# One trunk layer: four-branch mixer, cross-attention and gated convolutional FFN

A Trainium2 kernel in Tile, and a series of changes to it. Each change is traced through the code, then its result is given.

The kernel runs one layer over 256 tokens: four mixing branches, their gated merge, cross-attention and a feed-forward block, with a layer norm after each residual. Weight units arrive on the sync queue in three `raw` buffers, and `prep_one` splits each half unit into an F32R part and a remainder, `wh` and `wl`, held in two four-slot pools or, for halves in `spill`, in the 32-slot `g` pool. `chunk_tm`, `chunk_fm` and `skewed` take the halves in the fixed order of `_unit_list` and accumulate three partial products per half in PSUM. The branches, the norms and the attention are generators in `active`, which `step()` resumes after every half and which use the four `sd` banks. Under `tc.manual_schedule()` the order of the code sets each engine's order, tile dependencies supply the semaphores, and flags such as `fin` hold a generator until its input exists.

## The inputs

The reference program's inputs, by name, type and shape:

~~~text
x: float32 [1, 256, 2048]
mem: float32 [1, 256, 2048]
w_in: float32 [1, 2048, 13080]
nsa_cmp_pos: float32 [1, 2, 32, 64]
nsa_cmp_w: float32 [1, 2, 32, 64, 64]
hgrn_lb_logits: float32 [1, 512]
hgrn_norm_g: float32 [1, 512]
pool_w: float32 [1, 4, 128, 128]
pool_scale: float32 [1, 512]
sg_ln_g: float32 [1, 512]
sg_ln_b: float32 [1, 512]
sg_w: float32 [1, 4, 128, 128]
sg_b: float32 [1, 4, 128]
w_branch: float32 [1, 4, 512, 2048]
w_mix_out: float32 [1, 2048, 2048]
ln_mix_g: float32 [1, 2048]
ln_mix_b: float32 [1, 2048]
mem_ln_g: float32 [2048]
mem_ln_b: float32 [2048]
xattn_q: float32 [1, 2048, 512]
xattn_k: float32 [1, 2048, 512]
xattn_v: float32 [1, 2048, 512]
xattn_o: float32 [1, 512, 2048]
ln_x_g: float32 [1, 2048]
ln_x_b: float32 [1, 2048]
ffn_in: float32 [1, 2048, 11264]
ffn_conv_w: float32 [1, 3, 5632]
ffn_conv_b: float32 [1, 5632]
ffn_out: float32 [1, 5632, 2048]
ln_ffn_g: float32 [1, 2048]
ln_ffn_b: float32 [1, 2048]
~~~

## The kernel

This version passes the check below. Parts that the changes do not touch are left out, as marked.

~~~python
from contextlib import ExitStack
import numpy as np
import concourse.bass as bass
import concourse.tile as tile
from concourse import mybir
from concourse._compat import with_exitstack
F32 = mybir.dt.float32
F32R = mybir.dt.float32r
AF = mybir.ActivationFunctionType
ALU = mybir.AluOpType
AX = mybir.AxisListType
P = 128
T = 256
D = 2048
FF = 5632
EPS = 1e-5
ALPHA = 2.0 ** 0.25
NEG = -1e32
C_ID = 0
C_D0 = 128
C_D1 = 256
C_DC = 512
C_RM = 544
C_EPS = 545
C_MEMG = 546
C_MEMB = 562
C_MIXG = 578
C_MIXB = 594
C_LXG = 610
C_LXB = 626
C_PSC = 642
C_CW = 646
C_CB = 778
C_POS = 822
C_SEL = 886
C_END = 1014
def PLAN(v0):
    t = [3, 5, 7, 9] + [11, 12] + [13, 13, 14, 15, 15, 15] + [16, 16, 17, 17, 17, 17]
    return {v0 + i: v0 + a for i, a in enumerate(t)}
def PLAN2(v0):
    t = [15, 15, 15, 15, 15, 15, 17, 17, 18, 19, 20, 21]
    return {v0 + 6 + i: v0 + a for i, a in enumerate(t)}
FS = 6
WAIT2 = (5, 5)
LEVELS = (64, 32, 16, 8, 4, 2, 1)
CH_F, CH_Q, CH_I, CH_G = "hf", "hq", "hi", "hg"
@with_exitstack
def trunk_kernel(ctx: ExitStack, tc: tile.TileContext, A, out: bass.AP):
    nc = tc.nc
    ctx.enter_context(tc.manual_schedule())
    p_raw = ctx.enter_context(tc.tile_pool(name="raw", bufs=3))
    p_wh = ctx.enter_context(tc.tile_pool(name="wh", bufs=4))
    p_wl = ctx.enter_context(tc.tile_pool(name="wl", bufs=4))
    p_g = ctx.enter_context(tc.tile_pool(name="g", bufs=32))
    p_h = ctx.enter_context(tc.tile_pool(name="h", bufs=8))
    p_c = ctx.enter_context(tc.tile_pool(name="c", bufs=1))
    p_s = ctx.enter_context(tc.tile_pool(name="s", bufs=8))
    p_mm = ctx.enter_context(tc.tile_pool(name="mm", bufs=4, space=bass.MemoryType.PSUM))
    p_sd = ctx.enter_context(tc.tile_pool(name="sd", bufs=4, space=bass.MemoryType.PSUM))
    uid = [0]
    def nm(s):
        uid[0] += 1
        return f"{s}_{uid[0]}"
    def g_tile(shape, dt=F32, s="g"):
        return p_g.tile(shape, dt, tag="g", name=nm(s))
    def h_tile(shape, dt=F32, s="h"):
        return p_h.tile(shape, dt, tag="h", name=nm(s))
    def s_tile(n, s="s"):
        return p_s.tile([P, n], F32, tag=f"s{n}", name=nm(s))
    def mm_ps(s="mm"):
        return p_mm.tile([P, 512], F32, tag="mm", name=nm(s))
    def sd_ps(s="sd"):
        return p_sd.tile([P, 512], F32, tag="sd", name=nm(s))
    def rf(ap):
        return ap.bitcast(F32)
    V, S, G, PE = nc.vector, nc.scalar, nc.gpsimd, nc.tensor
    def split(h_out, l_out, src):
        S.copy(h_out, src)
        V.tensor_sub(l_out, src, rf(h_out))
# ... lines 80 to 84 left out
    XT = []
    def issue_x(k0, n):
        r = xraw[k0 // 4]
        nc.sync.dma_start(r[:, k0 % 4:k0 % 4 + n, :], A["xT"][:, k0:k0 + n, :])
    def issue_dma():
# ... lines 90 to 95 left out
        r = p_raw.tile([P, 4, n], F32, tag="raw", name=nm("raw"))
        rr = r.rearrange("p a n -> p (a n)")
        if u == 0:
            issue_x(0, 1)
            for q in range(4):
                nc.sync.dma_start(rr[:, q * n:(q + 1) * n], src[:, q * n:(q + 1) * n])
                if q < 3:
                    issue_x(q + 1, 1)
        else:
            if u < 4:
                issue_x(4 * u, 4)
            nc.sync.dma_start(rr, src)
        raws[u] = r
        st["dma"] += 1
    deep = 290
    spill = {i for i in range(8, deep) if i % 3 == 2}
    plan, plan2 = {}, {}
    def prep_one():
        i = st["prep"]
        u, hh = divmod(i, 2)
        if u >= len(units):
            return
        while st["dma"] <= u:
            issue_dma()
        n = units[u][1]
        r = raws[u]
        if i in spill:
            wh, wl = g_tile([P, 2, n], F32R, s="wh"), g_tile([P, 2, n], F32R, s="wl")
        else:
            wh = p_wh.tile([P, 2, n], F32R, tag="wh", name=nm("wh"))
            wl = p_wl.tile([P, 2, n], F32R, tag="wl", name=nm("wl"))
        if i < 8:
            x2 = g_tile([P, 2, 2, T], F32R, s="xT")
            XT.append(x2)
            step_ = 1 if i < 2 else 2
            for q in range(0, 2, step_):
                split(x2[:, q:q + step_, 0, :], x2[:, q:q + step_, 1, :], xraw[u][:, 2 * hh + q:2 * hh + q + step_, :])
                split(wh[:, q:q + step_, :], wl[:, q:q + step_, :], r[:, 2 * hh + q:2 * hh + q + step_, :])
        else:
            split(wh, wl, r[:, 2 * hh:2 * hh + 2, :])
        preps[i] = (wh, wl)
        st["prep"] += 1
        if hh == 1:
            del raws[u]
            issue_dma()
    cur = [0]
    def next_half(ahead=None):
        i = cur[0]
        cur[0] += 1
        if ahead is None:
            ahead = 4 if 8 <= i < deep - 4 else 2
        prep_to(plan.get(i, i + ahead))
        return preps.pop(i)
    def prep_to(i):
        while st["prep"] <= min(i, 2 * len(units) - 1):
            prep_one()
    active = []
    def step():
        for gen in list(active):
            try:
                next(gen)
            except StopIteration:
                active.remove(gen)
    def drain():
        while active:
            step()
    def tm_half(ps, X, hb, nk, w, t):
        wh, wl = w
        n = wh.shape[2]
        for j in range(2):
            first = hb == 0 and j == 0
            last = hb == nk // 2 - 1 and j == 1
            xh = X[hb][:, j, 0, t * P:(t + 1) * P]
            xl = X[hb][:, j, 1, t * P:(t + 1) * P]
            PE.matmul(ps[:, :n], xh, wh[:, j, :], start=first, stop=False)
            PE.matmul(ps[:, :n], xh, wl[:, j, :], start=False, stop=False)
            PE.matmul(ps[:, :n], xl, wh[:, j, :], start=False, stop=last)
    def skewed(parts, evac, keep=None):
        base = cur[0]
        ws = []
        for t in range(2):
            ps = keep[t] if keep else None
            for k, (X, hb, nk, ev) in enumerate(parts):
                if t == 0:
                    ws.append(next_half())
                if ps is None:
                    ps = mm_ps()
                tm_half(ps, X, hb, nk, ws[k], t)
                if ev is not None:
                    evac(ps, ev, t)
                    ps = None
                if t == 1:
                    prep_to(plan2.get(base + k, base + len(parts) + k))
                step()
    def chunk_tm(X, nk, evac):
        ps = [mm_ps(), mm_ps()]
        for hb in range(nk // 2):
            w = next_half()
            for t in range(2):
                tm_half(ps[t], X, hb, nk, w, t)
            if hb == nk // 2 - 1:
                evac(ps)
            step()
    def chunk_fm(X, nk, evac, alloc=None):
        ps = [(alloc or mm_ps)() for _ in range(4)]
        for hb in range(nk // 2):
            wh, wl = next_half()
            for c in range(4):
                for j in range(2):
                    first = hb == 0 and j == 0
                    last = hb == nk // 2 - 1 and j == 1
                    x2 = X[hb][:, j, :, :].rearrange("p a t -> p (a t)")
                    if first:
                        PE.matmul(ps[c], wh[:, j, c * P:(c + 1) * P], x2, start=True, stop=False)
                    PE.matmul(ps[c][:, :T], wl[:, j, c * P:(c + 1) * P], X[hb][:, j, 0, :], start=False, stop=False)
                    if not first:
                        PE.matmul(ps[c], wh[:, j, c * P:(c + 1) * P], x2, start=False, stop=last)
            if hb == nk // 2 - 1:
                evac(ps)
            step()
    def fm_sum(dst, ps, scale=1.0, shape=None):
        tmp = h_tile([P, T], s="fmt")
        S.activation(tmp, ps[:, T:], AF.Copy, scale=scale)
        src, t2 = ps[:, :T], tmp[:, :]
        if shape is not None:
            src, t2 = shape(src), shape(t2)
        V.scalar_tensor_tensor(dst, src, scale, t2, op0=ALU.mult, op1=ALU.add)
    cst = p_c.tile([P, C_END], F32, tag="cst", name="cst")
    ident = cst[:, C_ID:C_ID + P]
    eps = cst[:, C_EPS:C_EPS + 1]
    def consts():
        while st["dma"] < 4:
            yield
        nc.sync.dma_start(cst, A["cst"])
    def load(name, shape, s, pool=g_tile):
        t_ = pool(shape, s=s)
        G.dma_start(t_, A[name])
        return t_
    def load_row(name, n, s, pool=h_tile):
        t_ = pool([P, n], s=s)
        G.dma_start(t_, A[name].partition_broadcast(P))
        return t_
    BR = {}
    def br_alloc(n):
        BR[n] = [g_tile([P, 2, 2, T], F32R, s=f"br{n}") for _ in range(2)]
    done = set()
    hg = {}
    def hg_f(ps):
        fs = g_tile([P, 2, 512], s="hgf")
        for t in range(2):
            S.activation(fs[:, t, :], ps[t], AF.Sigmoid)
        hg["f"] = fs
# ... lines 248 to 255 left out
    def hg_i(ps):
        iv = g_tile([P, 2, 512], s="hgi")
        for t in range(2):
            S.copy(iv[:, t, :], ps[t])
        hg["i"] = iv
    def hg_g(ps):
        sg = g_tile([P, 2, 512], s="hgs")
        ng = load_row("norm_g", 512, "ng")
        for t in range(2):
            S.activation(sg[:, t, :], ps[t], AF.Silu)
            V.tensor_mul(sg[:, t, :], sg[:, t, :], ng)
        hg["sg"] = sg
    def hgrn():
        while st["dma"] < 5:
            yield
        lg = h_tile([P, 512], s="lg")
        nc.sync.dma_start(lg, A["lb_logits"].partition_broadcast(P))
        lbt = h_tile([P, 512], s="lb")
        oml = h_tile([P, 512], s="oml")
        hgm_raw = g_tile([P, 1024], s="hgmr")
        nc.sync.dma_start(hgm_raw, A["hgM"][:, 0:1024])
        hgm_raw2 = h_tile([P, 512], s="hgmr2")
        nc.sync.dma_start(hgm_raw2, A["hgM"][:, 640:1152])
        yield
        V.tensor_sub(lbt, lg, lg)
        S.activation(lbt, lbt, AF.Exp)
        yield
        V.reciprocal(oml, lbt)
        yield
        V.tensor_mul(lbt, lbt, oml)
        V.tensor_sub(lbt, lbt, lbt)
        V.tensor_scalar(oml, lbt, -1.0, 1.0, op0=ALU.mult, op1=ALU.add)
        hgm = g_tile([P, 1024], F32R, s="hgm")
        G.tensor_copy(hgm, hgm_raw)
        hgm2 = h_tile([P, 512], F32R, s="hgm2")
        G.tensor_copy(hgm2, hgm_raw2)
        hmask = load("hgmask", [P, 8, P], "hmask")
        yield
        while "f" not in hg:
            yield
        fs = hg["f"]
        lf = g_tile([P, 2, 512], s="lf")
        for t in range(2):
            f = fs[:, t, :]
            V.tensor_mul(f, f, oml)
            V.tensor_add(f, f, lbt)
            V.tensor_scalar(f, f, 1e-6, None, op0=ALU.max)
            S.activation(lf[:, t, :], f, AF.Ln)
            V.tensor_scalar(f, f, -1.0, 1.0, op0=ALU.mult, op1=ALU.add)
            yield
        lh = g_tile([P, 2, 512], F32R, s="lh")
        ll = g_tile([P, 2, 512], F32R, s="ll")
        for t in range(2):
            split(lh[:, t, :], ll[:, t, :], lf[:, t, :])
            yield
        while "q_ok" not in hg:
            yield
        qk = hg["qk"]
        for t in range(2):
            pt = sd_ps()
            for h in range(4):
                PE.transpose(pt[:, h * P:(h + 1) * P], fs[:, t, h * P:(h + 1) * P], ident)
            S.copy(qk[t][:, :, 0, :], pt.rearrange("p (h t) -> p h t", h=4))
            yield
        at = {}
        xs = {}
        def stage_a(h, t):
            x = g_tile([P, 8, P], s="X")
            for q in range(2):
                pe = sd_ps()
                for k, w in enumerate((lh, ll)):
                    c0 = t * P + q * 512
                    lhsT = w[:, t, h * P:(h + 1) * P]
                    rhs = hgm[:, c0:c0 + 512] if c0 + 512 <= 1024 else hgm2
                    PE.matmul(pe, lhsT, rhs, start=k == 0, stop=k == 1)
                S.activation(x[:, 4 * q:4 * q + 4, :], pe.rearrange("p (l t) -> p l t", l=4), AF.Exp)
            b = qk[t][:, h, :, :]
            ci, l0 = (0, 1) if t == 0 else (7, 0)
            V.tensor_mul(x[:, ci, :], x[:, ci, :], b[:, t, :])
            for n, m in enumerate(LEVELS):
                v = bass.AP(tensor=b.tensor, offset=b.offset, ap=[list(b.ap[0]), [2 * m, P // (2 * m)], [P + m, 2], [1, m]])
                xv = x[:, l0 + n, :].rearrange("p (b two m) -> p b two m", two=2, m=m)
                V.tensor_tensor(xv, xv, v, op=ALU.mult)
            xs[h, t] = (x, ci, l0)
        def stage_b(h, t):
            x, ci, l0 = xs[h, t]
            pm = g_tile([P, 8, P], s="Pm")
            for q in range(2):
                pp = sd_ps()
                for r in range(4):
                    n = 4 * q + r
                    o = pp[:, r * P:(r + 1) * P]
                    if n < 7:
                        PE.matmul(o, x[:, l0 + n, :], x[:, l0 + n, :], start=True, stop=True)
                    else:
                        PE.matmul(o, qk[t][:, h, 0, :], qk[t][:, h, 1, :], start=True, stop=True)
                V.tensor_mul(pm[:, 4 * q:4 * q + 4, :], pp.rearrange("p (l t) -> p l t", l=4), hmask[:, 4 * q:4 * q + 4, :])
            a = h_tile([P, 3, P], s="At") if t == 0 else at[h]
            at[h] = a
            V.tensor_reduce(out=a[:, t, :], in_=pm.rearrange("p l t -> p t l"), axis=AX.X, op=ALU.add)
            if t == 1:
                x0, c0, _ = xs[h, 0]
                pc = sd_ps()
                PE.matmul(pc[:, :P], x0[:, c0, :], x[:, ci, :], start=True, stop=True)
                S.copy(a[:, 2, :], pc[:, :P])
                del xs[h, 0], xs[h, 1]
# ... lines 362 to 366 left out
        hss = s_tile(8, "hss")
        def stage_c(h):
            a = at[h]
            po = sd_ps()
            hs = slice(h * P, (h + 1) * P)
            PE.matmul(po[:, :P], a[:, 0, :], iv[:, 0, hs], start=True, stop=True)
            PE.matmul(po[:, P:2 * P], a[:, 2, :], iv[:, 0, hs], start=True, stop=False)
            PE.matmul(po[:, P:2 * P], a[:, 1, :], iv[:, 1, hs], start=False, stop=True)
            S.copy(on[:, :, hs], po[:, :2 * P].rearrange("p (t c) -> p t c", t=2))
            sq = h_tile([P, 2, P], s="sq")
            for t in range(2):
                S.activation(sq[:, t, :], on[:, t, hs], AF.Square, accum_out=hss[:, 2 * h + t:2 * h + t + 1])
        its = [(h, t) for h in range(4) for t in range(2)]
        for n, (h, t) in enumerate(its):
            stage_a(h, t)
            yield
            stage_b(h, t)
            if n >= 3 and t == 1:
                stage_c(h - 1)
        yield
        yield
        stage_c(3)
        yield
        br_alloc(1)
        hr = s_tile(8, "hr")
        V.tensor_scalar(hr, hss, 1.0 / P, EPS, op0=ALU.mult, op1=ALU.add)
        S.activation(hr, hr, AF.Sqrt)
        V.reciprocal(hr, hr)
# ... lines 395 to 399 left out
        for t in range(2):
            pt = sd_ps()
            for h in range(4):
                PE.transpose(pt[:, h * P:(h + 1) * P], on[:, t, h * P:(h + 1) * P], ident)
            for q in range(2):
                o = BR[1][q]
                split(o[:, :, 0, t * P:(t + 1) * P], o[:, :, 1, t * P:(t + 1) * P],
                      pt[:, q * 256:(q + 1) * 256].rearrange("p (j t) -> p j t", j=2))
            yield
# ... lines 409 to 423 left out
    def ns_q(ps):
        qt = g_tile([P, 4, T], s="nq")
        for j in range(4):
            fm_sum(qt[:, j, :], ps[j], scale=0.125)
        ns["q"] = qt
# ... lines 429 to 439 left out
    def nsa_pre():
# ... lines 441 to 445 left out
        ns["kcb"] = p_c.tile([P, 2, 16], F32, tag="kcb", name="kcb")
        G.memset(ns["kcb"], 0.0)
        yield
    def nsa():
# ... lines 450 to 531 left out
        def stage_s(j, t):
            n = P * (t + 1)
            dd = cst[:, C_D0:C_D0 + P] if t == 0 else cst[:, C_D1:C_D1 + T]
            sp = g_tile([P, 4, n], s="S")
            mx = s_tile(4, "mx")
            sm = s_tile(4, "sm4")
            lhsT = qt[:, j, t * P:(t + 1) * P]
            for b in range(2 - (t == 0)):
                ps = sd_ps()
                if t == 0:
                    PE.matmul(ps, lhsT, kbv[:, :, 0:P], start=True, stop=True)
                    for g in range(2):
                        V.scalar_tensor_tensor(sp[:, g::2, :], dd.unsqueeze(1).to_broadcast([P, 2, P]), 2.0 ** -(4 * g + j + 1),
                                               ps.rearrange("p (b g s) -> p b g s", b=2, g=2)[:, :, g, :], op0=ALU.mult, op1=ALU.add)
                else:
                    PE.matmul(ps, lhsT, kb[:, b, :, :].rearrange("p g s -> p (g s)"), start=True, stop=True)
                    for g in range(2):
                        V.scalar_tensor_tensor(sp[:, 2 * b + g, :], dd, 2.0 ** -(4 * g + j + 1), ps[:, g * T:(g + 1) * T], op0=ALU.mult, op1=ALU.add)
            V.tensor_reduce(out=mx, in_=sp, axis=AX.X, op=ALU.max, negate=True)
            for n_ in range(4):
                S.activation(sp[:, n_, :], sp[:, n_, :], AF.Exp, bias=mx[:, n_:n_ + 1], accum_out=sm[:, n_:n_ + 1])
            V.reciprocal(sm, sm)
            c0 = 24 * t + 6 * j + 2
            V.tensor_mul(sm, sm, gs[:, c0:c0 + 4])
            for n_ in range(4):
                V.tensor_scalar(sp[:, n_, :], sp[:, n_, :], sm[:, n_:n_ + 1], None, op0=ALU.mult)
            pr[j, t] = sp
        pts = {}
        def stage_t(j, t):
            sp = pr.pop((j, t))
            pt_s = g_tile([P, t + 1, 4, P], s="PT")
            for k in range(t + 1):
                pt = sd_ps()
                for n_ in range(4):
                    PE.transpose(pt[:, n_ * P:(n_ + 1) * P], sp[:, n_, k * P:(k + 1) * P], ident)
                if k == 0:
                    S.copy(pt_s[:, k, :, :], pt.rearrange("p (n t) -> p n t", n=4))
                else:
                    V.tensor_copy(pt_s[:, k, :, :], pt.rearrange("p (n t) -> p n t", n=4))
            pts[j, t] = pt_s
        def stage_o(j, t):
            pt_s = pts.pop((j, t))
            po = sd_ps()
            k_ = 0
            tot = 4 * (t + 1) + 1
            for k in range(t + 1):
                for n_ in range(4):
                    b, g = divmod(n_, 2)
                    PE.matmul(po[:, :P], vp[:, k, b, g, :], pt_s[:, k, n_, :], start=k_ == 0, stop=False)
                    k_ += 1
            PE.matmul(po[:, :P], vcb[:, j, :], pcts[t], start=False, stop=True)
            o = BR[0][j // 2]
            split(o[:, j % 2, 0, t * P:(t + 1) * P], o[:, j % 2, 1, t * P:(t + 1) * P], po[:, :P])
        its = [(j, t) for t in range(2) for j in range(4)]
        for n in range(len(its) + 3):
            if n >= 3:
                stage_o(*its[n - 3])
            if 2 <= n < len(its) + 2:
                stage_t(*its[n - 2])
            yield
            if n < len(its):
                stage_s(*its[n])
            yield
        done.add(0)
    pl = {}
    def pl_c(ps):
        c = g_tile([P, 2, 512], s="plc")
        for t in range(2):
            S.copy(c[:, t, :], ps[t])
        pl["c"] = c
    def pool_mix():
        bands = []
        for i in range(2):
            b = g_tile([P, 2, 384], s="band")
            G.dma_start(b, A["band"][:, 2 * i:2 * i + 2, :])
            bands.append(b)
        pw = load("pool_w", [P, 4, P], "pw", pool=h_tile)
        while "c" not in pl or 0 not in done:
            yield
        c = pl["c"]
        br_alloc(2)
        yield
        for g in range(4):
            b = bands[g // 2][:, g % 2, :]
            pp = sd_ps()
            gs_ = slice(g * P, (g + 1) * P)
            PE.matmul(pp[:, :T], c[:, 0, gs_], b[:, 0:T], start=True, stop=False)
            PE.matmul(pp[:, P:T], c[:, 1, gs_], b[:, T:T + P], start=False, stop=True)
            pt = h_tile([P, T], s="plp")
            S.copy(pt, pp[:, :T])
            yield
            py = sd_ps()
            PE.matmul(py[:, :T], pw[:, g, :], pt, start=True, stop=True)
            y = h_tile([P, T], s="ply")
            V.tensor_scalar(y, py[:, :T], cst[:, C_PSC + g:C_PSC + g + 1], None, op0=ALU.mult)
            o = BR[2][g // 2]
            split(o[:, g % 2, 0, :], o[:, g % 2, 1, :], y)
            yield
        done.add(2)
    sgs = {}
    def sg_v(ps):
        v = g_tile([P, 2, 512], s="sgv")
        for t in range(2):
            S.activation(v[:, t, :], ps[t], AF.Gelu_apprx_tanh)
        sgs["v"] = v
    def sg_u(ps):
        u = g_tile([P, 4, T], s="sgu")
        for c in range(4):
            fm_sum(u[:, c, :], ps[c])
        S.activation(u, u, AF.Gelu_apprx_tanh)
        sgs["u"] = u
    def sgu():
# ... lines 644 to 670 left out
        for t in range(2):
# ... lines 672 to 680 left out
            yield
        done.add(3)
    active.append(consts())
    active.append(hgrn())
    chunk_tm(XT, 16, hg_f)
    chunk_fm(XT, 16, hg_q)
    chunk_tm(XT, 16, hg_i)
    active.append(nsa_pre())
    chunk_tm(XT, 16, hg_g)
    chunk_fm(XT, 16, ns_kv)
    active.append(nsa())
    chunk_tm(XT, 16, ns_v)
    chunk_fm(XT, 16, ns_q)
    chunk_tm(XT, 16, sg_v)
    active.append(sgu())
    chunk_fm(XT, 16, sg_u)
    active.append(pool_mix())
    chunk_tm(XT, 16, pl_c)
    MT = []
    def to_fm(tm, dst):
        for t in range(2):
            pt = sd_ps()
            for k in range(4):
                PE.transpose(pt[:, k * P:(k + 1) * P], tm[:, t, k * P:(k + 1) * P], ident)
            for q in range(2):
                o = dst[q]
                split(o[:, :, 0, t * P:(t + 1) * P], o[:, :, 1, t * P:(t + 1) * P],
                      pt[:, q * 256:(q + 1) * 256].rearrange("p (j t) -> p j t", j=2))
            yield
    def merge(dc, m, k, n):
        sig = g_tile([P, 2, 512], s="sig")
        def ev_gate(ps):
            for t in range(2):
                S.activation(sig[:, t, :], ps[t], AF.Sigmoid)
        def ev_y(ps):
            for t in range(2):
                if k == 0:
                    V.tensor_mul(m[:, t, :], ps[t], sig[:, t, :])
                else:
                    V.tensor_mul(sig[:, t, :], ps[t], sig[:, t, :])
                    V.tensor_add(m[:, t, :], m[:, t, :], sig[:, t, :])
        chunk_tm(XT, 16, ev_gate)
        while n not in done:
            step()
        chunk_tm(BR[n], 4, ev_y)
    for dc in range(4):
        m = g_tile([P, 2, 512], s="m")
        for k, n in enumerate((1, 0, 2, 3)):
            merge(dc, m, k, n)
        dst = [g_tile([P, 2, 2, T], F32R, s="mT") for _ in range(2)]
        MT += dst
        active.append(to_fm(m, dst))
    drain()
    def ln_stats(stt, t):
        mv = s_tile(2, "mv")
        V.bn_aggr(mv, stt[:, t, :, :].rearrange("p a b -> p (a b)"))
        rs = s_tile(1, "rs")
        S.activation(rs, mv[:, 1:2], AF.Sqrt, bias=eps)
        V.reciprocal(rs, rs)
        nmr = s_tile(1, "nmr")
        V.tensor_scalar(nmr, mv[:, 0:1], rs, -1.0, op0=ALU.mult, op1=ALU.mult)
        return rs, nmr, mv
    def fm_ln(z, stt, cg, cb, dst):
        for t in range(2):
            rs, nmr, _ = ln_stats(stt, t)
            S.activation(z[0][:, t, :], z[0][:, t, :], AF.Identity, bias=nmr, scale=rs)
            yield
            for n in range(4):
                if n < 3:
                    S.activation(z[n + 1][:, t, :], z[n + 1][:, t, :], AF.Identity, bias=nmr, scale=rs)
                pt = sd_ps()
                for k in range(4):
# ... lines 753 to 755 left out
                yield
    def tm_ln(z, stt, t, cg, cb, dst, wait):
        rs, nmr, _ = ln_stats(stt, t)
        def norm(n):
            zz = z[n][:, t, :]
            S.activation(zz, zz, AF.Identity, bias=nmr, scale=rs)
        norm(0)
        for _ in range(wait):
            yield
        for n in range(4):
            if n < 3:
                norm(n + 1)
            pt = sd_ps()
            for k in range(4):
                PE.transpose(pt[:, k * P:(k + 1) * P], z[n][:, t, k * P:(k + 1) * P], ident)
            affine_split(pt, n, t, cg, cb, dst)
            yield
    def affine_split(pt, n, t, cg, cb, dst):
        full = h_tile([P, 4, P], s="lnf")
        for k in range(4):
            c = 4 * n + k
            S.activation(full[:, k, :], pt[:, k * P:(k + 1) * P], AF.Identity, bias=cst[:, cb + c:cb + c + 1], scale=cst[:, cg + c:cg + c + 1])
        for q in range(2):
            o = dst[2 * n + q]
            split(o[:, :, 0, t * P:(t + 1) * P], o[:, :, 1, t * P:(t + 1) * P], full[:, 2 * q:2 * q + 2, :])
    def tm_affine(z, i):
        gg, bb = load_gain(i)
        yield
        for t in range(2):
            for n in range(4):
                h, r = divmod(n, 2)
                zz = z[n][:, t, :]
                G.tensor_mul(zz, zz, gg[h][:, 512 * r:512 * r + 512])
                G.tensor_add(zz, zz, bb[h][:, 512 * r:512 * r + 512])
                yield
    def load_gain(i):
        res = []
        for k in range(2):
            row = []
            for h in range(2):
                t_ = g_tile([P, 1024], s="gain")
                G.dma_start(t_, A["lnv"][2 * i + k, 1024 * h:1024 * h + 1024].partition_broadcast(P))
                row.append(t_)
            res.append(row)
        return res
    def new_x(k, s):
        return [g_tile([P, 2, 2, T], F32R, s=s) for _ in range(k)]
    MEMT = []
    def mem_gen():
# ... lines 805 to 813 left out
        for n in range(4):
            for t in range(2):
                V.bn_stats(stv[:, t, n, :], mt[n][:, t, :])
            yield
        MEMT.extend(new_x(8, "memT"))
        yield from fm_ln(mt, stv, C_MEMG, C_MEMB, MEMT)
    def residual(z, stv, done_t):
        def ev(ps, n, t):
            V.scalar_tensor_tensor(z[n][:, t, :], z[n][:, t, :], ALPHA, ps, op0=ALU.mult, op1=ALU.add)
            V.bn_stats(stv[:, t, n, :], z[n][:, t, :])
            if n == 3:
                done_t(t)
        return ev
    def residual_chunks(X, nk, z, stv, done_t, skew=4):
        ev = residual(z, stv, done_t)
        nh = nk // 2
        todo = [(n, hb) for n in range(4) for hb in range(nh)]
        ps = None
        for n, hb in todo[:-skew]:
            if hb == 0:
                ps = [mm_ps(), mm_ps()]
            w = next_half()
            for t in range(2):
                tm_half(ps[t], X, hb, nk, w, t)
            if hb == nh - 1:
                for t in range(2):
                    ev(ps[t], n, t)
                ps = None
            step()
        skewed([(X, hb, nk, n if hb == nh - 1 else None) for n, hb in todo[-skew:]], ev, ps)
    def new_stats():
        stt = s_tile(48, "stt")
        return stt.rearrange("p (t n s) -> p t n s", t=2, n=4)
    z = []
    for n in range(4):
        t_ = g_tile([P, 2, 512], s="xr")
        G.dma_start(t_, A["xr"][n])
        z.append(t_)
    active.append(mem_gen())
    stv = new_stats()
    X1 = []
    def ln1(t):
        if t == 0:
            X1.extend(new_x(8, "x1T"))
        active.append(tm_ln(z, stv, t, C_MIXG, C_MIXB, X1, (5, 5)[t]))
    residual_chunks(MT, 16, z, stv, ln1)
    kt = g_tile([P, 4, T], s="kT")
    qx = g_tile([P, 4, T], s="qxT")
    def ev_to(dst):
        def ev(ps):
            for h in range(4):
                fm_sum(dst[:, h, :], ps[h])
        return ev
    def v_half(lo, hi):
        for hb in range(lo, hi):
            w = next_half()
            for t in range(2):
                tm_half(psv[t], MEMT, hb, 16, w, t)
            if hb == 7:
                vx = g_tile([P, 2, 512], s="vx")
                for t in range(2):
                    S.copy(vx[:, t, :], psv[t])
                va["v"] = vx
            step()
    chunk_fm(MEMT, 16, ev_to(kt))
    psv = [sd_ps(), sd_ps()]
    v_half(0, 4)
    drain()
    active.append(tm_affine(z, 0))
    chunk_fm(X1, 16, ev_to(qx))
    va = {}
    OX = new_x(2, "oxT")
    xscale = 128.0 ** -0.5
    def xattn():
        pps = []
        for t in range(2):
            pr = g_tile([P, 4, T], s="xP")
            mx = s_tile(4, "mx")
            sm = s_tile(4, "sm4")
            for q in range(2):
                sp = sd_ps()
                for r in range(2):
                    h = 2 * q + r
                    PE.matmul(sp[:, r * T:(r + 1) * T], qx[:, h, t * P:(t + 1) * P], kt[:, h, :], start=True, stop=True)
                V.tensor_reduce(out=mx[:, 2 * q:2 * q + 2], in_=sp.rearrange("p (r m) -> p r m", r=2), axis=AX.X, op=ALU.max)
                V.tensor_scalar(mx[:, 2 * q:2 * q + 2], mx[:, 2 * q:2 * q + 2], -xscale, None, op0=ALU.mult)
                for r in range(2):
                    h = 2 * q + r
                    S.activation(pr[:, h, :], sp[:, r * T:(r + 1) * T], AF.Exp, bias=mx[:, h:h + 1], scale=xscale, accum_out=sm[:, h:h + 1])
            V.reciprocal(sm, sm)
            for h in range(4):
                V.tensor_scalar(pr[:, h, :], pr[:, h, :], sm[:, h:h + 1], None, op0=ALU.mult)
            pps.append(pr)
            yield
        pvs = []
        for t in range(2):
            pr = pps[t]
            pt_s = g_tile([P, 2, 4, P], s="xPT")
            for k in range(2):
                pt = sd_ps()
                for h in range(4):
                    PE.transpose(pt[:, h * P:(h + 1) * P], pr[:, h, k * P:(k + 1) * P], ident)
                S.copy(pt_s[:, k, :, :], pt.rearrange("p (h t) -> p h t", h=4))
            pvs.append(pt_s)
            yield
        while "v" not in va:
            yield
        vx = va["v"]
        for t in range(2):
            po = sd_ps()
            for h in range(4):
                for k in range(2):
                    PE.matmul(po[:, h * P:(h + 1) * P], vx[:, k, h * P:(h + 1) * P], pvs[t][:, k, h, :], start=k == 0, stop=k == 1)
            for q in range(2):
                o = OX[q]
                split(o[:, :, 0, t * P:(t + 1) * P], o[:, :, 1, t * P:(t + 1) * P],
                      po[:, q * 256:(q + 1) * 256].rearrange("p (j t) -> p j t", j=2))
            yield
    v0 = cur[0]
    o0, f0 = v0 + 4, v0 + 12
    spill.update([o0 + 1, o0 + 3, o0 + 5, o0 + 6, o0 + 7, f0, f0 + 1])
    plan.update(PLAN(v0))
    plan2.update(PLAN2(v0))
    active.append(xattn())
    v_half(4, 8)
    stv2 = new_stats()
    drain()
    X2 = []
    def ln2(t):
        if t == 0:
            X2.extend(new_x(8, "x2T"))
        active.append(tm_ln(z, stv2, t, C_LXG, C_LXB, X2, WAIT2[t]))
    residual_chunks(OX, 4, z, stv2, ln2, skew=6)
    UT = {}
    def ffn_gate(ps, c, gall):
        for k in range(4):
            f = 4 * c + k
            gt = h_tile([P, T + 2], s="gt")
            G.memset(gt[:, 0:2], 0.0)
            fm_sum(gt[:, 2:], ps[k])
            yield
            ac = h_tile([P, T], s="ac")
            cw = C_CW + 3 * f
            V.tensor_scalar(ac, gt[:, 0:T], cst[:, cw:cw + 1], cst[:, C_CB + f:C_CB + f + 1], op0=ALU.mult, op1=ALU.add)
            V.scalar_tensor_tensor(ac, gt[:, 1:T + 1], cst[:, cw + 1:cw + 2], ac, op0=ALU.mult, op1=ALU.add)
            V.scalar_tensor_tensor(ac, gt[:, 2:T + 2], cst[:, cw + 2:cw + 3], ac, op0=ALU.mult, op1=ALU.add)
            S.activation(gall[:, k, :], ac, AF.Silu)
            yield
    def ffn_up(ps, c, gall):
        for k in range(4):
            f = 4 * c + k
            u = h_tile([P, T], s="uf")
            fm_sum(u, ps[k])
            yield
            V.tensor_mul(u, u, gall[:, k, :])
            o = ut(f)
            split(o[:, f % 2, 0, :], o[:, f % 2, 1, :], u)
            yield
    def ut(f):
        if f // 2 not in UT:
            UT[f // 2] = g_tile([P, 2, 2, T], F32R, s="uT")
        return UT[f // 2]
    def ffn(c):
        gall = g_tile([P, 4, T], s="gall")
        chunk_fm(X2, 16, lambda ps: active.append(ffn_gate(ps, c, gall)))
        chunk_fm(X2, 16, lambda ps: active.append(ffn_up(ps, c, gall)), alloc=sd_ps)
    def up_first(up, gall):
        ps = [mm_ps(), mm_ps()]
        skewed([(X2, hb, 16, None) for hb in range(FS)], None, ps)
        for hb in range(FS, 8):
            w = next_half()
            for t in range(2):
                tm_half(ps[t], X2, hb, 16, w, t)
                if hb == 7:
                    S.copy(up[:, t, :], ps[t])
            step()
        def rest():
            yield
            for k in range(4):
                pt = mm_ps()
                for t in range(2):
                    PE.transpose(pt[:, t * P:(t + 1) * P], up[:, t, k * P:(k + 1) * P], ident)
                S.copy(upT[:, k, :], pt[:, :T])
                yield
            while not fin:
                yield
            for k in range(4):
                V.tensor_mul(upT[:, k, :], upT[:, k, :], gall[:, k, :])
                o = ut(k)
                split(o[:, k % 2, 0, :], o[:, k % 2, 1, :], upT[:, k, :])
                yield
        fin = []
        upT = g_tile([P, 4, T], s="upT")
        active.append(rest())
        def gate0(ps):
            def go():
                yield from ffn_gate(ps, 0, gall)
                fin.append(1)
            active.append(go())
        chunk_fm(X2, 16, gate0, alloc=sd_ps)
    up_first(g_tile([P, 2, 512], s="up0"), g_tile([P, 4, T], s="gall"))
    def save():
        yield from tm_affine(z, 1)
        for n in range(4):
            nc.sync.dma_start(A["x2"][n], z[n])
    active.append(save())
    for c in range(1, 11):
        ffn(c)
    z = []
    for n in range(4):
        t_ = g_tile([P, 2, 512], s="xr2")
        G.dma_start(t_, A["x2"][n])
        z.append(t_)
    gain3 = load_gain(2)
    stv3 = new_stats()
    def ln3(t):
        def go():
            rs, nmr, mv = ln_stats(stv3, t)
            for n in range(4):
                h, r = divmod(n, 2)
                zz = z[n][:, t, :]
                gg, bb = (gain3[k][h][:, 512 * r:512 * r + 512] for k in range(2))
                if n == 0:
                    V.scalar_tensor_tensor(zz, zz, mv[:, 0:1], gg, op0=ALU.subtract, op1=ALU.mult)
                    V.scalar_tensor_tensor(zz, zz, rs, bb, op0=ALU.mult, op1=ALU.add)
                else:
                    S.activation(zz, zz, AF.Identity, bias=nmr, scale=rs)
                    e = G if n == 2 else V
                    e.tensor_mul(zz, zz, gg)
                    e.tensor_add(zz, zz, bb)
                nc.sync.dma_start(out[t * P:(t + 1) * P, n * 512:(n + 1) * 512], zz)
                if t == 0:
                    yield
        active.append(go())
    residual_chunks(UT, 44, z, stv3, ln3)
    drain()
def _shape_constants():
    p = np.arange(P)
    s = np.arange(T)
    c = np.zeros((P, C_MEMG), np.float32)
    c[:, C_ID:C_ID + P] = np.eye(P)
    d0 = p[:, None] - s[None, :P]
    c[:, C_D0:C_D0 + P] = np.where(d0 >= 0, -d0, NEG)
    d1 = P + p[:, None] - s[None, :]
    c[:, C_D1:C_D1 + T] = np.where(d1 >= 0, -d1, NEG)
    for t in range(2):
        dc = P * t + p[:, None] - (16 * np.arange(15)[None, :] + 31)
        c[:, C_DC + 16 * t:C_DC + 16 * t + 15] = np.where(dc >= 0, -dc, NEG)
        c[:, C_DC + 16 * t + 15] = NEG
    c[:, C_RM] = p >= 31
# ... lines 1064 to 1089 left out
    return c, hm.reshape(P, 1152), mask, band, vm
def _units(w, cols):
    k = w.shape[0]
    return np.ascontiguousarray(w[:, cols].reshape(k // 512, 4, P, -1).transpose(0, 2, 1, 3))
def _layout(i):
    L = {}
# ... lines 1096 to 1099 left out
    b0, c0, d0, m0 = 1304, 3352, 3864, 4888
    def blk(o):
        return np.arange(o, o + 512)
    seq = []
    for cols in (blk(b0 + 512), blk(b0), blk(b0 + 1024), blk(b0 + 1536), np.concatenate([kv[0], kv[1], kv[2], kv[4]])):
        seq.append(_units(w_in, cols))
    L["wv"] = _units(w_in, np.concatenate([kv[3], kv[5], gcols])).reshape(4, P, -1)
    for cols in (qcols, blk(d0 + 512), blk(d0), blk(c0)):
        seq.append(_units(w_in, cols))
    wb = i["w_branch"][0]
    arows = np.arange(512).reshape(2, 4, 64).transpose(1, 0, 2).reshape(-1)
    for dc in range(4):
        for n in (1, 0, 2, 3):
            seq.append(_units(w_in, blk(m0 + n * D + dc * 512)))
            w = wb[n][arows] if n == 0 else wb[n]
            seq.append(_units(w, blk(dc * 512)))
    for n in range(4):
        seq.append(_units(i["w_mix_out"][0], blk(n * 512)))
    seq.append(_units(i["xattn_k"][0], blk(0)))
    wv = _units(i["xattn_v"][0], blk(0))
    seq += [wv[:2], _units(i["xattn_q"][0], blk(0)), wv[2:]]
    for n in range(4):
        seq.append(_units(i["xattn_o"][0], blk(n * 512)))
    fi = i["ffn_in"][0]
    for c in range(11):
        pair = [_units(fi, blk(c * 512)), _units(fi, blk(FF + c * 512))]
        seq += pair if c else pair[::-1]
    for n in range(4):
        seq.append(_units(i["ffn_out"][0], blk(n * 512)))
    L["wa"] = np.concatenate(seq, 0).reshape(-1, P, 2048)
    L["xT"] = np.ascontiguousarray(i["x"][0].T.reshape(16, P, T).transpose(1, 0, 2))
    L["xr"] = np.ascontiguousarray(i["x"][0].reshape(2, P, 4, 512).transpose(2, 1, 0, 3))
# ... lines 1132 to 1134 left out
    sel[:16] = np.tile(np.eye(16, dtype=np.float32), 8)
    def pv(a):
        return a.reshape(-1, P).T
    cw = i["ffn_conv_w"][0].reshape(3, 44, P).transpose(2, 1, 0).reshape(P, 132)
    pos = i["nsa_cmp_pos"][0]
# ... lines 1140 to 1158 left out
def _unit_list(A):
    u = [(A["wa"][k], 512) for k in range(A["wa"].shape[0])]
    return u[:20] + [(A["wv"][k], 280) for k in range(4)] + u[20:]
def kernel(**inputs):
# ... lines 1163 to 1168 left out
    for name, a in lay.items():
        arrays[f"in_{name}"] = a
        A[name] = nc.dram_tensor(f"in_{name}", a.shape, mybir.dt.from_np(a.dtype), kind="ExternalInput").ap()
    A["units"] = _unit_list(A)
    A["x2"] = nc.dram_tensor("x2_scratch", (4, P, 2, 512), F32, kind="Internal").ap()
    out = nc.dram_tensor("out_0", (T, D), F32, kind="ExternalOutput").ap()
# ... lines 1175 to 1179 left out
~~~

## The check

Each version is built for the chip and then run in the instruction-level simulator with its race detector on. The run must end, and the outputs must be finite and agree with the reference within bounds. A version can fail by a data race (a PSUM bank conflict among them), a semaphore race, a deadlock, NaN or inf, wrong values, a read of memory that it has not written, or a refusal by the build. The simulator fills memory that was never written with NaN and refuses most reads of bytes that still belong to an earlier tile. Tile gives a tile its slot at its first write; tiles of one tag take their slots in the order in which the code first writes them, while other ready work may be reordered; a deadlock over slots is found when the kernel is built.

## Change 1, to the kernel above

~~~diff
--- before.py
+++ after.py
@@ -273,9 +273,9 @@
         lbt = h_tile([P, 512], s="lb")
         oml = h_tile([P, 512], s="oml")
         hgm_raw = g_tile([P, 1024], s="hgmr")
-        nc.sync.dma_start(hgm_raw, A["hgM"][:, 0:1024])
+        G.dma_start(hgm_raw, A["hgM"][:, 0:1024])
         hgm_raw2 = h_tile([P, 512], s="hgmr2")
-        nc.sync.dma_start(hgm_raw2, A["hgM"][:, 640:1152])
+        G.dma_start(hgm_raw2, A["hgM"][:, 640:1152])
         yield
         V.tensor_sub(lbt, lg, lg)
         S.activation(lbt, lbt, AF.Exp)
@@ -381,11 +381,9 @@
             stage_a(h, t)
             yield
             stage_b(h, t)
-            if n >= 3 and t == 1:
-                stage_c(h - 1)
-        yield
-        yield
-        stage_c(3)
+            if t == 1:
+                yield
+                stage_c(h)
         yield
         br_alloc(1)
         hr = s_tile(8, "hr")
@@ -583,11 +581,11 @@
             o = BR[0][j // 2]
             split(o[:, j % 2, 0, t * P:(t + 1) * P], o[:, j % 2, 1, t * P:(t + 1) * P], po[:, :P])
         its = [(j, t) for t in range(2) for j in range(4)]
-        for n in range(len(its) + 3):
-            if n >= 3:
-                stage_o(*its[n - 3])
-            if 2 <= n < len(its) + 2:
-                stage_t(*its[n - 2])
+        for n in range(len(its) + 2):
+            if n >= 2:
+                stage_o(*its[n - 2])
+            if 1 <= n <= len(its):
+                stage_t(*its[n - 1])
             yield
             if n < len(its):
                 stage_s(*its[n])
~~~

The change issues the two `hgM` loads from the gpsimd queue, runs `stage_c(h)` one yield after each head's last `stage_b`, and shortens the `nsa` stage pipeline by one iteration. Two things are to be checked: whether every `stage_t` and `stage_o` finds its `pr` or `pts` entry already produced and all eight are drained, and whether `at[h]` and `iv` are complete before `stage_c(h)` reads them.

`stage_s(*its[n])` fills `pr` in turn `n`, for `n` from 0 to 7. `stage_t(*its[n - 1])` runs for `n` from 1 to 8 and pops the entry made one turn earlier. `stage_o(*its[n - 2])` runs for `n` from 2 to 9 and stands before `stage_t` in its turn, so its `pts` entry dates from the turn before. `range(len(its) + 2)` is ten turns: eight pops of each dictionary, both empty at `done.add(0)`.

`stage_b(h, 0)` writes `a[:, 0, :]`; `stage_b(h, 1)` writes `a[:, 1, :]` and `a[:, 2, :]`. The new `stage_c(h)` follows both by a yield, so all three planes precede its matmuls. `hg_i` copies both planes of `iv` before it sets `hg["i"]`. The four calls fill all eight columns of `hss` before `hr` reads them.

The `hgM` loads now share a queue with `G.tensor_copy(hgm, hgm_raw)`. Issue order would not suffice: the Trainium skill's page "DMA: Bandwidth & Descriptors" counts data as landed only at the full completion increment. The copy's read of the tile carries that wait.

Verdict: it passes the check.

Result: the version passed the check.

## Change 2, to the kernel above

~~~diff
--- before.py
+++ after.py
@@ -35,11 +35,10 @@
 C_SEL = 886
 C_END = 1014
 def PLAN(v0):
-    t = [3, 5, 7, 9] + [11, 12] + [13, 13, 14, 15, 15, 15] + [16, 16, 17, 17, 17, 17]
+    t = [5, 6, 7, 8] + [10, 11] + [12, 12, 12, 13, 13, 14] + [15, 15, 16, 17, 17, 18]
     return {v0 + i: v0 + a for i, a in enumerate(t)}
 def PLAN2(v0):
-    t = [15, 15, 15, 15, 15, 15, 17, 17, 18, 19, 20, 21]
-    return {v0 + 6 + i: v0 + a for i, a in enumerate(t)}
+    return {v0 + 6 + i: v0 + 14 for i in range(6)}
 FS = 6
 WAIT2 = (5, 5)
 LEVELS = (64, 32, 16, 8, 4, 2, 1)
~~~

The change replaces the preparation targets in `PLAN` and reduces `PLAN2` to six entries that all point at `v0 + 14`. Two things are to be checked: whether each prepared half's `wh` and `wl` slots can be freed without work queued behind its own `split`, and whether the halves `v0 + 12` onward, now without `PLAN2` entries, get default targets that the four slots can serve.

`v0` is 292, past `deep`, so `spill` puts only `v0 + 5`, `+ 7` and `+ 9` to `+ 13` in `g`; `v0 + 14` onward use the four `wh` slots. `skewed` in `up_first` reads `v0 + 12` to `v0 + 17` with `t` = 0, then all six again with `t` = 1. In turn 5 of the first pass `plan` asks for `v0 + 18`, when `v0 + 14` to `v0 + 17` have each been read at most once.

Its `S.copy(h_out, src)` needs the slot of `v0 + 14`, freed by the matmuls of `hb` = 2 with `t` = 1. Those read `X2[2]`, written by `affine_split` for `n` = 1, `t` = 1. Five yields of `WAIT2` put `n` = 0 in turn 4's step and `n` = 1 in turn 5's, after the copy. The Trainium skill's page "PSUM — Partial Sum Buffer" makes ScalarE's queue strict FIFO. The copy waits for the matmul, the matmul for `X2[2]`, and `X2[2]` for ScalarE work behind the copy.

The defaults, `v0 + 18 + k`, belong to the second pass, which is never finished.

Verdict: it deadlocks.

Result: the version deadlocked.

~~~text
DeadlockException: Deadlock detected!
Tile wh_1325_7514 (needed by I-7516, InstTensorCopy from kernel.py::77) is waiting for a slot of tag 'wh' of pool 'wh' (bufs=4); all of that tag's slots are held by wh_1284_7309, wh_1311_7424, wh_1318_7471, wh_1320_7481.
Tile raw_1345_7628 (needed by I-7629, InstDMACopy from kernel.py::106) is waiting for a slot of tag 'raw' of pool 'raw' (bufs=3); all of that tag's slots are held by raw_1322_7485, raw_1333_7570, raw_1340_7606.
If the tiles on a line above must be live at the same time, raise bufs= for their tag or give some of them another tag.
  line 1174, in kernel: with _tile.TileContext(nc) as tc:
~~~

## Change 3, to the kernel above

~~~diff
--- before.py
+++ after.py
@@ -1012,13 +1012,11 @@
             active.append(go())
         chunk_fm(X2, 16, gate0, alloc=sd_ps)
     up_first(g_tile([P, 2, 512], s="up0"), g_tile([P, 4, T], s="gall"))
-    def save():
-        yield from tm_affine(z, 1)
-        for n in range(4):
-            nc.sync.dma_start(A["x2"][n], z[n])
-    active.append(save())
+    for n in range(4):
+        nc.sync.dma_start(A["x2"][n], z[n])
     for c in range(1, 11):
         ffn(c)
+    drain()
     z = []
     for n in range(4):
         t_ = g_tile([P, 2, 512], s="xr2")
@@ -1033,15 +1031,14 @@
                 h, r = divmod(n, 2)
                 zz = z[n][:, t, :]
                 gg, bb = (gain3[k][h][:, 512 * r:512 * r + 512] for k in range(2))
-                if n == 0:
+                if n % 2:
+                    S.activation(zz, zz, AF.Identity, bias=nmr, scale=rs)
+                    G.tensor_mul(zz, zz, gg)
+                    G.tensor_add(zz, zz, bb)
+                else:
                     V.scalar_tensor_tensor(zz, zz, mv[:, 0:1], gg, op0=ALU.subtract, op1=ALU.mult)
                     V.scalar_tensor_tensor(zz, zz, rs, bb, op0=ALU.mult, op1=ALU.add)
-                else:
-                    S.activation(zz, zz, AF.Identity, bias=nmr, scale=rs)
-                    e = G if n == 2 else V
-                    e.tensor_mul(zz, zz, gg)
-                    e.tensor_add(zz, zz, bb)
-                nc.sync.dma_start(out[t * P:(t + 1) * P, n * 512:(n + 1) * 512], zz)
+                (S if n % 2 else nc.sync).dma_start(out[t * P:(t + 1) * P, n * 512:(n + 1) * 512], zz)
                 if t == 0:
                     yield
         active.append(go())
@@ -1116,8 +1113,8 @@
     for n in range(4):
         seq.append(_units(i["w_mix_out"][0], blk(n * 512)))
     seq.append(_units(i["xattn_k"][0], blk(0)))
-    wv = _units(i["xattn_v"][0], blk(0))
-    seq += [wv[:2], _units(i["xattn_q"][0], blk(0)), wv[2:]]
+    seq.append(_units(i["xattn_q"][0], blk(0)))
+    seq.append(_units(i["xattn_v"][0], blk(0)))
     for n in range(4):
         seq.append(_units(i["xattn_o"][0], blk(n * 512)))
     fi = i["ffn_in"][0]
~~~

The change stores `z` to `A["x2"]` directly instead of through `save()`, drains before the reload, redistributes `ln3` over engines and queues, and packs all `xattn_q` units before `xattn_v`. Two things are to be checked: whether the stored `z` holds the values the last residual needs, gain and bias included, and whether the unit order in `seq` matches the order in which `next_half` consumes halves.

The stored `z` was last written by `norm` in `tm_ln`: `S.activation(zz, zz, AF.Identity, bias=nmr, scale=rs)`, mean and deviation only. `C_LXG` and `C_LXB` enter `full` in `affine_split` and go to `X2`. The gain and bias of `z` came from `tm_affine(z, 1)`, which read rows 2 and 3 of `A["lnv"]`; `load_gain(0)` and `load_gain(2)` read rows 0, 1, 4 and 5. `A["x2"]` therefore holds bare normalised rows, and the last residual scales those by `ALPHA`.

After the eight halves of `xattn_k` the code takes four in `v_half(0, 4)`, eight in `chunk_fm(X1, 16, ev_to(qx))` and four in `v_half(4, 8)`. `seq` now holds four `xattn_q` units, then four `xattn_v` units, two halves each. So `MEMT[0]` to `MEMT[3]` meet query units 0 and 1, `X1[0]` to `X1[3]` query units 2 and 3, and `X1[4]` to `X1[7]` value units 0 and 1. These units have one shape, so nothing refuses. This fault is met first, in the value projection; the missing affine adds to it, and wrong values reach `out`.

Verdict: it gives wrong values.

Result: the version gave wrong values.

~~~text
output 0 (1, 256, 2048): relative error 1.288e+00 (under 2e-2 is asked for); farthest at (0, 2, 641): 1.8897268772125244 for -4.344780921936035
~~~

## Change 4, to the kernel above

~~~diff
--- before.py
+++ after.py
@@ -34,14 +34,6 @@
 C_POS = 822
 C_SEL = 886
 C_END = 1014
-def PLAN(v0):
-    t = [3, 5, 7, 9] + [11, 12] + [13, 13, 14, 15, 15, 15] + [16, 16, 17, 17, 17, 17]
-    return {v0 + i: v0 + a for i, a in enumerate(t)}
-def PLAN2(v0):
-    t = [15, 15, 15, 15, 15, 15, 17, 17, 18, 19, 20, 21]
-    return {v0 + 6 + i: v0 + a for i, a in enumerate(t)}
-FS = 6
-WAIT2 = (5, 5)
 LEVELS = (64, 32, 16, 8, 4, 2, 1)
 CH_F, CH_Q, CH_I, CH_G = "hf", "hq", "hi", "hg"
 @with_exitstack
@@ -109,7 +101,6 @@
         st["dma"] += 1
     deep = 290
     spill = {i for i in range(8, deep) if i % 3 == 2}
-    plan, plan2 = {}, {}
     def prep_one():
         i = st["prep"]
         u, hh = divmod(i, 2)
@@ -144,7 +135,7 @@
         cur[0] += 1
         if ahead is None:
             ahead = 4 if 8 <= i < deep - 4 else 2
-        prep_to(plan.get(i, i + ahead))
+        prep_to(i + ahead)
         return preps.pop(i)
     def prep_to(i):
         while st["prep"] <= min(i, 2 * len(units) - 1):
@@ -170,22 +161,18 @@
             PE.matmul(ps[:, :n], xh, wh[:, j, :], start=first, stop=False)
             PE.matmul(ps[:, :n], xh, wl[:, j, :], start=False, stop=False)
             PE.matmul(ps[:, :n], xl, wh[:, j, :], start=False, stop=last)
-    def skewed(parts, evac, keep=None):
+    def skewed(parts, evac, ahead=0):
         base = cur[0]
         ws = []
         for t in range(2):
-            ps = keep[t] if keep else None
-            for k, (X, hb, nk, ev) in enumerate(parts):
+            for k, (ps, X, hb, nk, ev) in enumerate(parts):
                 if t == 0:
-                    ws.append(next_half())
-                if ps is None:
-                    ps = mm_ps()
-                tm_half(ps, X, hb, nk, ws[k], t)
+                    ws.append(next_half(min(2, len(parts) - 1 - k) if not ahead else ahead))
+                tm_half(ps[t], X, hb, nk, ws[k], t)
                 if ev is not None:
-                    evac(ps, ev, t)
-                    ps = None
-                if t == 1:
-                    prep_to(plan2.get(base + k, base + len(parts) + k))
+                    evac(ps[t], ev, t)
+                if t == 1 and not ahead:
+                    prep_to(base + len(parts) + k)
                 step()
     def chunk_tm(X, nk, evac):
         ps = [mm_ps(), mm_ps()]
@@ -824,23 +811,25 @@
             if n == 3:
                 done_t(t)
         return ev
-    def residual_chunks(X, nk, z, stv, done_t, skew=4):
+    def residual_chunks(X, nk, z, stv, done_t, ahead=0):
         ev = residual(z, stv, done_t)
         nh = nk // 2
         todo = [(n, hb) for n in range(4) for hb in range(nh)]
-        ps = None
-        for n, hb in todo[:-skew]:
+        banks = {}
+        for n, hb in todo[:-4]:
             if hb == 0:
-                ps = [mm_ps(), mm_ps()]
+                banks[n] = [mm_ps(), mm_ps()]
             w = next_half()
             for t in range(2):
-                tm_half(ps[t], X, hb, nk, w, t)
+                tm_half(banks[n][t], X, hb, nk, w, t)
             if hb == nh - 1:
                 for t in range(2):
-                    ev(ps[t], n, t)
-                ps = None
+                    ev(banks[n][t], n, t)
             step()
-        skewed([(X, hb, nk, n if hb == nh - 1 else None) for n, hb in todo[-skew:]], ev, ps)
+        for n, hb in todo[-4:]:
+            if n not in banks:
+                banks[n] = [mm_ps(), mm_ps()]
+        skewed([(banks[n], X, hb, nk, n if hb == nh - 1 else None) for n, hb in todo[-4:]], ev, ahead)
     def new_stats():
         stt = s_tile(48, "stt")
         return stt.rearrange("p (t n s) -> p t n s", t=2, n=4)
@@ -864,22 +853,8 @@
             for h in range(4):
                 fm_sum(dst[:, h, :], ps[h])
         return ev
-    def v_half(lo, hi):
-        for hb in range(lo, hi):
-            w = next_half()
-            for t in range(2):
-                tm_half(psv[t], MEMT, hb, 16, w, t)
-            if hb == 7:
-                vx = g_tile([P, 2, 512], s="vx")
-                for t in range(2):
-                    S.copy(vx[:, t, :], psv[t])
-                va["v"] = vx
-            step()
     chunk_fm(MEMT, 16, ev_to(kt))
-    psv = [sd_ps(), sd_ps()]
-    v_half(0, 4)
     drain()
-    active.append(tm_affine(z, 0))
     chunk_fm(X1, 16, ev_to(qx))
     va = {}
     OX = new_x(2, "oxT")
@@ -929,21 +904,24 @@
                 split(o[:, :, 0, t * P:(t + 1) * P], o[:, :, 1, t * P:(t + 1) * P],
                       po[:, q * 256:(q + 1) * 256].rearrange("p (j t) -> p j t", j=2))
             yield
-    v0 = cur[0]
-    o0, f0 = v0 + 4, v0 + 12
-    spill.update([o0 + 1, o0 + 3, o0 + 5, o0 + 6, o0 + 7, f0, f0 + 1])
-    plan.update(PLAN(v0))
-    plan2.update(PLAN2(v0))
+    def ev_v(ps):
+        vx = g_tile([P, 2, 512], s="vx")
+        for t in range(2):
+            S.copy(vx[:, t, :], ps[t])
+        va["v"] = vx
     active.append(xattn())
-    v_half(4, 8)
+    chunk_tm(MEMT, 16, ev_v)
+    gain2 = load_gain(1)
     stv2 = new_stats()
     drain()
     X2 = []
     def ln2(t):
         if t == 0:
             X2.extend(new_x(8, "x2T"))
-        active.append(tm_ln(z, stv2, t, C_LXG, C_LXB, X2, WAIT2[t]))
-    residual_chunks(OX, 4, z, stv2, ln2, skew=6)
+        active.append(tm_ln(z, stv2, t, C_LXG, C_LXB, X2, (4, 4)[t]))
+    first = cur[0] + 4
+    spill.update(range(first, first + 4))
+    residual_chunks(OX, 4, z, stv2, ln2, ahead=4)
     UT = {}
     def ffn_gate(ps, c, gall):
         for k in range(4):
@@ -979,8 +957,8 @@
         chunk_fm(X2, 16, lambda ps: active.append(ffn_up(ps, c, gall)), alloc=sd_ps)
     def up_first(up, gall):
         ps = [mm_ps(), mm_ps()]
-        skewed([(X2, hb, 16, None) for hb in range(FS)], None, ps)
-        for hb in range(FS, 8):
+        skewed([(ps, X2, hb, 16, None) for hb in range(4)], None)
+        for hb in range(4, 8):
             w = next_half()
             for t in range(2):
                 tm_half(ps[t], X2, hb, 16, w, t)
~~~

The change removes `PLAN`, `PLAN2`, `v_half` and the `tm_affine(z, 0)` generator, computes the value projection in one `chunk_tm` after the query projection, loads `gain2`, and reworks `skewed` around preallocated banks. Two things are to be checked: whether the halves consumed by `chunk_fm(X1, ...)` and `chunk_tm(MEMT, ...)` match the order in `seq`, and whether `z` carries its first gain and bias into the second residual.

After `chunk_fm(MEMT, 16, ev_to(kt))` has taken the eight halves of `xattn_k`, the code now takes eight in `chunk_fm(X1, 16, ev_to(qx))` and eight in `chunk_tm(MEMT, 16, ev_v)`. The diff leaves `seq += [wv[:2], _units(i["xattn_q"][0], blk(0)), wv[2:]]` alone: four value halves, eight query halves, four value halves. `next_half` hands them out by position. `X1[0]` to `X1[3]` thus meet value rows 0 to 1023, `X1[4]` to `X1[7]` query rows 0 to 1023, and `MEMT[0]` to `MEMT[3]` query rows 1024 to 2047. Only `MEMT[4]` to `MEMT[7]` get their own rows. Each of these units is 512 columns wide, so the products build, and `qx` and `vx` are wrong.

`z` leaves the first norm through `norm`, which applies `rs` and `nmr` alone; `C_MIXG` and `C_MIXB` go to `X1`. `tm_affine(z, 0)` gave `z` rows 0 and 1 of `A["lnv"]` and is gone, while `gain2` holds rows 2 and 3 and is not applied there. The second residual therefore scales a bare `z`, a second fault, met after the projections. Wrong values reach `out`.

Verdict: it gives wrong values.

Result: the version gave wrong values.

~~~text
output 0 (1, 256, 2048): relative error 1.287e+00 (under 2e-2 is asked for); farthest at (0, 33, 30): -4.360591888427734 for 2.7967209815979004
~~~
